# Two-group attention layer followed by a routed expert layer

A Trainium2 kernel in raw Bass, and a series of changes to it. Each change is traced through the code, then its result is given.

The kernel first computes two groups of attention heads for 256 tokens, then routes every token to four of 32 experts and runs the experts in slots of 64 tokens. Each turn of the final loop handles two slots, `n = i * 2 + b`: SP loads weights into `GU` and `DN`, Pool picks the slot's expert in `select`, VectorE builds `sel` and `selG`, and TensorE gathers tokens, multiplies by the weights and scatters results. ScalarE copies the transposed gates from `ps_b` to `GT` and each slot's result from `ps_a` to `y_sb`. TensorE adds slot n - 1 with `scatter(1 - b, False)` in the middle of slot n, then gathers for slot n + 1. Semaphore counts alone order the engines: step lists such as `POOL` before the loop, and counters such as `gu_used`, `xet_done`, `gt_ready` and `y_ready` inside it.

## The inputs

The reference program's inputs, by name, type and shape:

~~~text
x: float32 [1, 256, 1024]
attn_norm_g: float32 [1, 1024]
w_in: float32 [1, 1024, 2112]
a_q_norm_g: float32 [1, 64]
a_k_norm_g: float32 [1, 64]
rel_bias: float32 [32, 8]
q_a_norm_g: float32 [1, 256]
w_q_b: float32 [1, 256, 768]
kv_a_norm_g: float32 [1, 256]
w_kv_b: float32 [1, 256, 1024]
b_q_norm_g: float32 [1, 192]
b_k_norm_g: float32 [1, 192]
w_out: float32 [1, 1024, 1024]
ffn_norm_g: float32 [1, 1024]
router_w: float32 [1, 1024, 32]
router_b: float32 [1, 32]
w_gate_up: float32 [1, 32, 1024, 2048]
b_gate_up: float32 [1, 32, 2048]
w_down: float32 [1, 32, 1024, 1024]
b_down: float32 [1, 32, 1024]
~~~

## The kernel

This version passes the check below. Parts that the changes do not touch are left out, as marked.

~~~python
from contextlib import ExitStack
import numpy as np
import concourse.bass as bass
from concourse import mybir
F32 = mybir.dt.float32
I32 = mybir.dt.int32
ALU = mybir.AluOpType
ACT = mybir.ActivationFunctionType
AX = mybir.AxisListType.X
P = 128
SEQ, D = 256, 1024
TT = SEQ // P
KD = D // P
HALF = 512
A_HEADS, A_DIM, A_WIDTH = 8, 64, 512
B_HEADS, NOPE, ROPE, V_DIM = 4, 128, 64, 128
QK_DIM = NOPE + ROPE
LORA = 256
C_COL = 3 * A_WIDTH
KPE_COL = C_COL + 2 * LORA
IN_W = KPE_COL + ROPE
EXPERTS, TOP_K, FF = 32, 4, 1024
LIMIT, ALPHA = 7.0, 1.702
EPS = 1e-6
BUCKETS, MAX_DIST = 32, 2048
NEG = -1e30
LOW = -3e38
SLOT = 64
MAX_MORE = 16
MORE = MAX_MORE + 2
SLOTS = EXPERTS + MORE
GAIN_DMAS = 13
NCHUNK, DCHUNK = 4, 2
def constants():
    eye = np.eye(P, dtype=np.float32)
    iota = np.tile(np.arange(64, dtype=np.float32), (P, 1))
# ... lines 37 to 46 left out
    slot_expert = np.tile(np.arange(EXPERTS, dtype=np.float32), (P, 1))
# ... lines 48 to 56 left out
    c_rel = np.concatenate([onehot, np.tile(lnc, (BUCKETS, 1))], 1)
    return np.ascontiguousarray(c_all, np.float32), np.ascontiguousarray(c_rel, np.float32)
C_ALL_W = 2 * P + 64 + P + P + 2 * P + TT * ROPE * 2 + 1 + EXPERTS
class Steps:
    def __init__(self, sem, names):
        self.sem, self.names, self.next = sem, list(names), 0
        assert len(set(self.names)) == len(self.names)
    def at(self, name):
        return self.names.index(name) + 1
    def done(self, name, instruction):
        assert self.names[self.next] == name, (self.names[self.next], name)
        self.next += 1
        instruction.then_inc(self.sem, 1)
def layer_kernel(nc, x, attn_norm_g, w_in, a_q_norm_g, a_k_norm_g, rel_bias, q_a_norm_g, w_q_b, kv_a_norm_g,
                 w_kv_b, b_q_norm_g, b_k_norm_g, w_out, ffn_norm_g, router_w, router_b, w_gate_up, b_gate_up,
                 w_down, b_down, c_all, c_rel, out):
    with ExitStack() as ctx:
        def sb(name, shape, dt=F32):
            return ctx.enter_context(nc.sbuf_tensor(name, shape, dt))
        def sem(name):
            return ctx.enter_context(nc.semaphore(name))
        ring = sb("ring", [P, 2 * KD * 2 * FF])
        dring = sb("dring", [P, KD * D])
        GU = [ring[:, b * KD * 2 * FF:(b + 1) * KD * 2 * FF].rearrange("p (k n) -> p k n", k=KD) for b in range(2)]
        DN = dring[:, :].rearrange("p (k n) -> p k n", k=KD)
# ... lines 82 to 101 left out
        dram_bias = nc.dram_tensor("dram_bias", (A_HEADS, 384), F32)
        def cut(t, at, n):
            return t[:, at:at + n]
# ... lines 105 to 117 left out
        T = ring[:, KD * 2 * FF:]
        t0 = 0
        def tcut(n):
            nonlocal t0
            t0 += n
            return T[:, t0 - n:t0]
# ... lines 124 to 152 left out
        def scut(n):
            nonlocal s0
            s0 += n
            return st[:, s0 - n:s0]
# ... lines 157 to 170 left out
        def rcut(n):
            nonlocal r0
            r0 += n
            return rt[:, r0 - n:r0]
# ... lines 175 to 179 left out
        R = mt[:, 0:1024]
# ... lines 181 to 194 left out
        hT = mt[:, 2560:3072]
        y_sb = mt[:, 3072:3584]
        GT = [mt[:, 3584:3840], mt[:, 3840:4096]]
        sel = [mt[:, 4096 + 128 * b:4224 + 128 * b].rearrange("p (t j) -> p t j", t=TT) for b in range(2)]
# ... lines 199 to 203 left out
        bank = [ctx.enter_context(nc.psum_tensor(f"bank{i}", [P, HALF], F32)) for i in range(8)]
# ... lines 205 to 226 left out
        jobs += [(f"mT{t}{g}", "act", f"mT{t}{g}") for t in range(2) for g in range(2)]
        jobs += [(f"oP{t}{g}", "dve", f"oP{t}{g}") for t in range(2) for g in range(2)]
        jobs += [(f"hT{t}{g}", "dve", f"hT{t}{g}") for t in range(2) for g in range(2)]
        jobs += [("lg0", "dve", "lg0"), ("lg1", "dve", "lg1")]
        jobs += [("rank0", "dve", "pos0"), ("rank1", "dve", "pos1"), ("cnt", "dve", "cnt"), ("cum", "dve", "cum"),
                 ("table", "dve", "table"), ("gateT", "act", "gateT")]
        job_at = {n: i for i, (n, _, _) in enumerate(jobs)}
        pe_steps, dve_steps, act_steps, pool_steps = sem("pe_steps"), sem("dve_steps"), sem("act_steps"), sem("pool_steps")
        PE = Steps(pe_steps, [n for n, _, _ in jobs] + ["y_start"])
        ACTS = Steps(act_steps,
                     ["sqx0", "sqx1"]
                     + [f"{n}{t}" for t in range(2) for n in ("pC", "pE", "sqc", "sqc_b", "sqe")]
                     + ["pK0", "pK1"] + [f"band{g}" for g in range(4)]
                     + [f"{n}{t}" for t in range(2) for n in ("qba", "qbb", "kva", "kvb", "sqq", "sqk", "pQ", "sqa")]
                     + ["pV0", "pV1"]
                     + [f"{n}{t}" for t in range(2) for n in ("tnk", "trq", "trk", "tak")]
                     + [f"e{t}{h}" for t in range(2) for h in range(12)]
                     + [f"P1{g}" for g in range(0, 6, 2)]
                     + [f"mT{t}{g}" for t in range(2) for g in range(2)]
                     + ["sq2_0", "sq2_1", "exp0", "exp1", "gateT"])
        DVE = Steps(dve_steps,
                    ["rx0", "rx1", "gains", "ga", "gb", "rel"]
                    + [f"xT{t}{g}" for t in range(2) for g in range(2)]
                    + ["rc0", "rc1"]
                    + ["cT0", "cT1"]
                    + [f"{n}{t}" for t in range(2) for n in ("sumq", "rq", "sumk", "addk", "rk", "sumA", "rAq", "rAk", "nscale", "kpe", "kscale")]
                    + [f"{n}{t}" for t in range(2) for n in ("tnq", "taq")]
                    + [x for n, (t, hs) in heads_of.items() if t == 0 for x in [f"{n}{h}" for h in hs]] + ["max0"]
                    + [x for n, (t, hs) in heads_of.items() if t == 1 for x in [f"{n}{h}" for h in hs]] + ["max1"]
                    + ["rden0", "P00", "P01", "P02", "vA0", "vB0", "rden1", "P11", "P13", "P15", "vA1", "vB1"]
                    + ["oP00", "oP01", "r20", "hn0", "oP10", "oP11", "r21", "hn1"]
                    + [f"hT{t}{g}" for t in range(2) for g in range(2)]
                    + ["low", "low4", "first0"]
                    + [f"{n}{t}" for t in range(2) for n in ("lg", "max8_", "top", "nm1_", "rep", "mask")]
                    + ["cnt", "x1", "x2", "x3", "cum", "td", "tge", "tlt", "tA", "tR", "tE", "table", "first_m", "first", "slots_e", "main_e", "pairsum", "turns"]
                    + [f"{n}{t}" for t in range(2) for n in ("gm", "gden", "grd", "gate")]
                    + ["posr0", "pos0", "posr1", "pos1"])
        POOL = Steps(pool_steps,
                     ["half", "px0", "px1", "pc0", "pc1"]
                     + [f"{n}{t}" for t in range(2) for n in ("gk", "kc", "ks1", "ks2", "kadd")]
                     + [f"{n}{t}" for t in range(2) for n in ("gq", "qc", "qs1", "qs2", "qadd", "pq", "pk", "pa")]
                     + ["p20", "p21", "zero_G", "zero_b"])
        ld = {n: sem("ld_" + n) for n in ("x0", "x1", "gains", "const", "wC", "wK", "wQ", "wV", "lora", "rel", "small", "wout",
                                          "bias_a", "b_gu", "b_dn")}
        st_bias = sem("st_bias")
        st_out = sem("st_out")
        gu_loaded = [[sem(f"gu_loaded{b}{c}") for c in range(NCHUNK)] for b in range(2)]
        dn_loaded = [sem(f"dn_loaded{c}") for c in range(DCHUNK)]
        gu_used, dn_used = sem("gu_used"), sem("dn_used")
        select_steps, sel_ready = sem("select_steps"), sem("sel_ready")
        xet_done, xet_ready = sem("xet_done"), sem("xet_ready")
        gt_done, gt_ready = sem("gt_done"), sem("gt_ready")
        gate_ready, up_ready, upgate_ready = sem("gate_ready"), sem("up_ready"), sem("upgate_ready")
        sig_ready, h_ready = sem("sig_ready"), sem("h_ready")
        t_done, hT_ready = sem("t_done"), sem("hT_ready")
        y_ready, y_final, out_ready = sem("y_ready"), sem("y_final"), sem("out_ready")
        SEL_OPS = 3
        def fill(t, c):
            return t[:, c * (KD // NCHUNK):(c + 1) * (KD // NCHUNK), :]
        def gu_dram(e, c):
            rows = D // NCHUNK
            w = w_gate_up[e] if isinstance(e, int) else w_gate_up[bass.ds(e, 1)].rearrange("a d f -> (a d) f")
            return w[c * rows:(c + 1) * rows, :].rearrange("(k p) f -> p k f", p=P)
        def dn_dram(e, c):
            rows = FF // DCHUNK
            w = w_down[e] if isinstance(e, int) else w_down[bass.ds(e, 1)].rearrange("a d f -> (a d) f")
            return w[c * rows:(c + 1) * rows, :].rearrange("(k p) f -> p k f", p=P)
        def dn_fill(c):
            return DN[:, c * (KD // DCHUNK):(c + 1) * (KD // DCHUNK), :]
        block = ctx.enter_context(nc.Block())
        @block.sync
        def _(sp):
            w_rows = w_in[0].rearrange("(k p) n -> p k n", p=P)
            sp.dma_start(xs[:, 0, :], x[0, 0:P, :]).then_inc(ld["x0"], 16)
            sp.dma_start(ca[:, :], c_all[:, :]).then_inc(ld["const"], 16)
            sp.dma_start(xs[:, 1, :], x[0, P:SEQ, :]).then_inc(ld["x1"], 16)
            sp.dma_start(w_in_sb[:, :, C_COL:C_COL + 512], w_rows[:, :, C_COL:C_COL + 512]).then_inc(ld["wC"], 16)
            sp.dma_start(w_kpe[:, :, :], w_rows[:, :, KPE_COL:KPE_COL + ROPE]).then_inc(ld["wC"], 16)
            sp.dma_start(w_in_sb[:, :, 512:1024], w_rows[:, :, 512:1024]).then_inc(ld["wK"], 16)
            sp.dma_start(wqb, w_q_b[0].rearrange("(k p) n -> p k n", p=P)).then_inc(ld["lora"], 16)
            sp.dma_start(wkvb, w_kv_b[0].rearrange("(k p) n -> p k n", p=P)).then_inc(ld["lora"], 16)
            sp.dma_start(w_in_sb[:, :, 0:512], w_rows[:, :, 0:512]).then_inc(ld["wQ"], 16)
            sp.dma_start(w_in_sb[:, :, 1024:1536], w_rows[:, :, 1024:1536]).then_inc(ld["wV"], 16)
            sp.dma_start(w_out_sb[:, :, :], w_out[0].rearrange("(k p) n -> p k n", p=P)).then_inc(ld["wout"], 16)
            sp.wait_ge(pe_steps, PE.at("pV1"))
            for c in range(NCHUNK):
                sp.dma_start(fill(GU[0], c), gu_dram(0, c)).then_inc(gu_loaded[0][c], 16)
            sp.wait_ge(pe_steps, PE.at("oP11"))
            for c in range(DCHUNK):
                sp.dma_start(dn_fill(c), dn_dram(0, c)).then_inc(dn_loaded[c], 16)
            for c in range(NCHUNK):
                sp.dma_start(fill(GU[1], c), gu_dram(1, c)).then_inc(gu_loaded[1][c], 16)
            for c in range(DCHUNK):
                sp.wait_ge(dn_used, c + 1)
                sp.dma_start(dn_fill(c), dn_dram(1, c)).then_inc(dn_loaded[c], 16)
            sp.wait_ge(dve_steps, DVE.at("turns"))
            n_turns = sp.value_load(turns[0:1, 0:1], min_val=EXPERTS // 2, max_val=(EXPERTS + MAX_MORE) // 2)
            with sp.Fori(1, n_turns) as i:
                for b in range(2):
                    e = sp.value_load(slot_e[0:1, bass.ds(i * 2 + b, 1)], min_val=0, max_val=EXPERTS - 1)
                    for c in range(NCHUNK):
                        sp.wait_ge(gu_used, (i * 2 + (b - 2)) * NCHUNK + c + 1)
                        sp.dma_start(fill(GU[b], c), gu_dram(e, c)).then_inc(gu_loaded[b][c], 16)
                    for c in range(DCHUNK):
                        sp.wait_ge(dn_used, (i * 2 + (b - 1)) * DCHUNK + c + 1)
                        sp.dma_start(dn_fill(c), dn_dram(e, c)).then_inc(dn_loaded[c], 16)
            for t in range(TT):
                sp.wait_ge(out_ready, 2 * t + 2)
                sp.dma_start(out[0, t * P:(t + 1) * P, :], y_out[:, t, :]).then_inc(st_out, 16)
            sp.wait_ge(st_out, 32)
        @block.tensor
        def _(pe):
            def begin(name):
                n = job_at[name]
                if n >= 8:
                    _, engine, step = jobs[n - 8]
                    if engine == "dve":
                        pe.wait_ge(dve_steps, DVE.at(step))
                    else:
                        pe.wait_ge(act_steps, ACTS.at(step))
                return bank[n % 8]
# ... lines 348 to 361 left out
            def project(name, t, w, n):
                b = begin(name)
                pe.wait_ge(dve_steps, DVE.at(f"xT{t}1"))
                for k in range(KD):
                    last = nc.tensor.matmul(b[:, 0:n], xT[:, k, t * P:(t + 1) * P], w[:, k, :], start=k == 0, stop=k == KD - 1)
                PE.done(name, last)
            def latent(t):
                pe.wait_ge(dve_steps, DVE.at(f"cT{t}"))
                for name, k0, w, n0, n in (("qba", 0, wqb, 0, 384), ("qbb", 0, wqb, 384, 384), ("kva", 2, wkvb, 0, 512), ("kvb", 2, wkvb, 512, 512)):
                    b = begin(f"{name}{t}")
                    for k in range(2):
                        last = nc.tensor.matmul(b[:, 0:n], cT[:, k0 + k, t * P:(t + 1) * P], w[:, k, n0:n0 + n], start=k == 0, stop=k == 1)
                    PE.done(f"{name}{t}", last)
# ... lines 375 to 400 left out
            def turn(name, blocks, rows=P):
                b = begin(name)
                for j, src in enumerate(blocks):
                    last = nc.tensor.transpose(b[0:rows, j * P:(j + 1) * P], src, ident)
                PE.done(name, last)
            for t in range(TT):
# ... lines 407 to 409 left out
                turn(f"tnk{t}", [kvb[:, t, h, 0:NOPE] for h in range(B_HEADS)])
                pe.wait_ge(pool_steps, POOL.at(f"qadd{t}"))
                turn(f"trq{t}", [sq[:, 1024 + t * 512:1024 + t * 512 + 256].rearrange("p (h r) -> p h r", h=4)[:, h, :] for h in range(4)], ROPE)
                pe.wait_ge(dve_steps, DVE.at(f"kscale{t}"))
# ... lines 414 to 431 left out
            def value(h, key_tile):
                if h < A_HEADS:
                    return pr[:, key_tile, 1024 + h * A_DIM:1024 + (h + 1) * A_DIM]
                return kvb[:, key_tile, h - A_HEADS, NOPE:NOPE + V_DIM]
# ... lines 436 to 510 left out
                    last = nc.tensor.matmul(y_acc[t][h][:, :], gateT[:, t * P:(t + 1) * P], b_dn[:, h * HALF:(h + 1) * HALF],
                                            start=True, stop=False, skip_group_check=True)
            PE.done("y_start", last)
            def gather(b, ready):
                pe.wait_ge(sel_ready, ready)
                for k in range(KD):
                    for t in range(TT):
                        last = nc.tensor.matmul(ps_a[:, k * SLOT:(k + 1) * SLOT], hn[:, t, k * P:(k + 1) * P], sel[b][:, t, :],
                                                start=t == 0, stop=t == TT - 1)
                last.then_inc(xet_done, 1)
                for t in range(TT):
                    last = nc.tensor.transpose(ps_b[:, t * P:(t + 1) * P], selG[b][:, t].rearrange("p d j -> p (d j)"), ident)
                last.then_inc(gt_done, 1)
            def scatter(b, stop):
                for t in range(TT):
                    for h in range(2):
                        last = nc.tensor.matmul(y_acc[t][h][:, :], GT[b][64 * h:64 * h + 64, t * P:(t + 1) * P],
                                                y_sb[64 * h:64 * h + 64, :], start=False, stop=stop, skip_group_check=True)
                return last
            gather(0, 1)
            pe.wait_ge(pool_steps, POOL.at("zero_b"))
            pe.wait_ge(ld["b_gu"], 16)
            n_turns = pe.value_load(turns[0:1, 0:1], min_val=EXPERTS // 2, max_val=(EXPERTS + MAX_MORE) // 2)
            with pe.Fori(0, n_turns) as i:
                for b in range(2):
                    n = i * 2 + b
                    pe.wait_ge(xet_ready, n + 1)
                    for u, ps in enumerate((ps_gate, ps_up)):
                        for h in range(2):
                            nc.tensor.matmul(ps[64 * h:64 * h + 64, :], onehot[b], b_gu[:, u * FF + h * HALF:u * FF + (h + 1) * HALF],
                                             start=True, stop=False)
                    for c in range(NCHUNK):
                        pe.wait_ge(gu_loaded[b][c], (i + 1) * 16)
                        for k in range(c * KD // NCHUNK, (c + 1) * KD // NCHUNK):
                            for u, ps in enumerate((ps_gate, ps_up)):
                                for h in range(2):
                                    last = nc.tensor.matmul(ps[64 * h:64 * h + 64, :], xeT[b][:, k * SLOT:(k + 1) * SLOT],
                                                            GU[b][:, k, u * FF + h * HALF:u * FF + (h + 1) * HALF],
                                                            start=False, stop=k == KD - 1)
                        last.then_inc(gu_used, 1)
                        if c == 1:
                            pe.wait_ge(y_ready, n + 1)
                            pe.wait_ge(gt_ready, n + 1)
                            scatter(1 - b, False)
                            gather(1 - b, n + 2)
                    pe.wait_ge(h_ready, n + 1)
                    pe.wait_ge(gt_ready, n + 2)
                    for c in range(4):
                        last = nc.tensor.transpose(ps_b[:, c * P:(c + 1) * P], h_sb[:, c * P:(c + 1) * P], ident)
                    last.then_inc(t_done, 1)
                    pe.wait_ge(hT_ready, n + 1)
                    pe.wait_ge(xet_ready, n + 2)
                    for c in range(DCHUNK):
                        pe.wait_ge(dn_loaded[c], (n + 1) * 16)
                        for k in range(c * KD // DCHUNK, (c + 1) * KD // DCHUNK):
                            o = (k % 4) * P + (k // 4) * SLOT
                            for h in range(2):
                                last = nc.tensor.matmul(ps_a[64 * h:64 * h + 64, :], hT[:, o:o + SLOT], DN[:, k, h * HALF:(h + 1) * HALF],
                                                        start=k == 0, stop=k == KD - 1)
                        last.then_inc(dn_used, 1)
            pe.wait_ge(y_ready, n_turns * 2 + 1)
            scatter(1, True).then_inc(y_final, 1)
        @block.scalar
        def _(act):
            def own(name):
                act.wait_ge(act_steps, ACTS.at(name))
            for r, (g, n) in enumerate(((attn_norm_g, 8), (ffn_norm_g, 8), (q_a_norm_g, 2), (kv_a_norm_g, 2))):
                at = (0, 8, 16, 18)[r]
                act.dma_start(gr[at:at + n, :], g[0].rearrange("(k p) -> k p", p=P)).then_inc(ld["gains"], 16)
            act.dma_start(gr[20:21, 0:64], a_q_norm_g[0:1, :]).then_inc(ld["gains"], 16)
            act.dma_start(gr[20:21, 64:128], a_q_norm_g[0:1, :]).then_inc(ld["gains"], 16)
            act.dma_start(gr[21:22, 0:64], a_k_norm_g[0:1, :]).then_inc(ld["gains"], 16)
            act.dma_start(gr[21:22, 64:128], a_k_norm_g[0:1, :]).then_inc(ld["gains"], 16)
            act.dma_start(gr[22:23, :], b_q_norm_g[0:1, 0:NOPE]).then_inc(ld["gains"], 16)
            act.dma_start(gr[23:24, :], b_k_norm_g[0:1, 0:NOPE]).then_inc(ld["gains"], 16)
            act.dma_start(gq_rope[:, :], b_q_norm_g[0:1, NOPE:QK_DIM].to_broadcast([P, ROPE])).then_inc(ld["gains"], 16)
            act.dma_start(gk_rope[:, :], b_k_norm_g[0:1, NOPE:QK_DIM].to_broadcast([P, ROPE])).then_inc(ld["gains"], 16)
            act.dma_start(router_bias[:, :], router_b[0:1, :].to_broadcast([P, EXPERTS])).then_inc(ld["gains"], 16)
            act.dma_start(w_router[:, :, :], router_w[0].rearrange("(k p) e -> p k e", p=P)).then_inc(ld["small"], 16)
            act.dma_start(rel_tab, c_rel[:, :]).then_inc(ld["rel"], 16)
            act.dma_start(rel_sb, rel_bias[:, :]).then_inc(ld["rel"], 16)
            for t in range(TT):
                act.wait_ge(ld[f"x{t}"], 16)
                ACTS.done(f"sqx{t}", nc.scalar.activation(sq[:, 0:D], xs[:, t, :], ACT.Square, scale=float(D) ** -0.5, accum_out=r_x[:, t:t + 1]))
                own(f"sqx{t}")
            act.wait_ge(dve_steps, DVE.at("rel"))
            act.dma_start(dram_bias[:, :], rel_rev).then_inc(st_bias, 16)
            def scaled(name, o, n, r):
                act.wait_ge(pe_steps, PE.at(name))
                ACTS.done(name, nc.scalar.activation(o, bank[job_at[name] % 8][:, 0:n], ACT.Copy, scale=r))
            for t in range(TT):
                act.wait_ge(pool_steps, POOL.at(f"px{t}"))
                scaled(f"pC{t}", pr[:, t, C_COL:C_COL + 512], 512, r_x[:, t:t + 1])
                scaled(f"pE{t}", pr[:, t, KPE_COL:IN_W], ROPE, r_x[:, t:t + 1])
                own(f"pE{t}")
                for g, n in ((0, "sqc"), (1, "sqc_b")):
                    ACTS.done(f"{n}{t}", nc.scalar.activation(sq[:, 0:LORA], pr[:, t, C_COL + g * LORA:C_COL + (g + 1) * LORA], ACT.Square,
                                                              scale=float(LORA) ** -0.5, accum_out=r_c[:, t, g:g + 1]))
                    own(f"{n}{t}")
                ACTS.done(f"sqe{t}", nc.scalar.activation(sq[:, 0:ROPE], pr[:, t, KPE_COL:IN_W], ACT.Square, accum_out=s_kpe[:, t:t + 1]))
                own(f"sqe{t}")
            act.wait_ge(st_bias, 16)
            act.dma_start(hankel.rearrange("p (h k) -> p h k", h=A_HEADS), bass.AP(dram_bias, 0, [[1, P], [384, A_HEADS], [1, SEQ]])).then_inc(ld["bias_a"], 16)
            for t in range(TT):
                scaled(f"pK{t}", pr[:, t, 512:1024], 512, r_x[:, t:t + 1])
            for g in range(4):
                act.wait_ge(pe_steps, PE.at(f"band{g}"))
                ACTS.done(f"band{g}", nc.scalar.activation(bias_a[:, 2 * g:2 * g + 2, :].rearrange("p h k -> p (h k)"),
                                                           bank[job_at[f"band{g}"] % 8][:, :], ACT.Copy))
            for t in range(TT):
                act.wait_ge(pool_steps, POOL.at(f"pc{t}"))
                q_flat = qb[:, t].rearrange("p h n -> p (h n)")
                k_flat = kvb[:, t].rearrange("p h n -> p (h n)")
                scaled(f"qba{t}", q_flat[:, 0:384], 384, r_c[:, t, 0:1])
                scaled(f"qbb{t}", q_flat[:, 384:768], 384, r_c[:, t, 0:1])
                scaled(f"kva{t}", k_flat[:, 0:512], 512, r_c[:, t, 1:2])
                scaled(f"kvb{t}", k_flat[:, 512:1024], 512, r_c[:, t, 1:2])
                own(f"qbb{t}")
                if t:
                    act.wait_ge(dve_steps, DVE.at(f"sumk{t - 1}"))
                    act.wait_ge(dve_steps, DVE.at(f"sumA{t - 1}"))
                ACTS.done(f"sqq{t}", nc.scalar.activation(sqw[:, 0:768], q_flat, ACT.Square))
                own(f"kvb{t}")
                ACTS.done(f"sqk{t}", nc.scalar.activation(sqw[:, 768:1280].rearrange("p (h n) -> p h n", h=4), kvb[:, t, :, 0:NOPE], ACT.Square))
                scaled(f"pQ{t}", pr[:, t, 0:512], 512, r_x[:, t:t + 1])
                own(f"pQ{t}")
                if t:
                    act.wait_ge(dve_steps, DVE.at(f"sumA{t - 1}"))
                ACTS.done(f"sqa{t}", nc.scalar.activation(sq[:, 0:1024], pr[:, t, 0:1024], ACT.Square))
            for t in range(TT):
                scaled(f"pV{t}", pr[:, t, 1024:1536], 512, r_x[:, t:t + 1])
            def copied(name, o, i):
                act.wait_ge(pe_steps, PE.at(name))
                ACTS.done(name, nc.scalar.activation(o, i, ACT.Copy))
            def of(name, rows=P):
                return bank[job_at[name] % 8][0:rows, :].rearrange("p (h t) -> p h t", h=4)
# ... lines 647 to 670 left out
            copied("gateT", gateT, bank[job_at["gateT"] % 8][0:EXPERTS, 0:SEQ])
            act.wait_ge(pool_steps, POOL.at("zero_b"))
            act.dma_start(b_gu[0:EXPERTS, :], b_gate_up[0]).then_inc(ld["b_gu"], 16)
            act.wait_ge(gt_done, 1)
            nc.scalar.activation(GT[0], ps_b[:, 0:SEQ], ACT.Copy).then_inc(gt_ready, 1)
            n_turns = act.value_load(turns[0:1, 0:1], min_val=EXPERTS // 2, max_val=(EXPERTS + MAX_MORE) // 2)
            with act.Fori(0, n_turns) as i:
                for b in range(2):
                    n = i * 2 + b
                    act.wait_ge(gt_done, n + 2)
                    nc.scalar.activation(GT[1 - b], ps_b[:, 0:SEQ], ACT.Copy).then_inc(gt_ready, 1)
                    act.wait_ge(gate_ready, n + 1)
                    nc.scalar.activation(h_sb, g_sb, ACT.Sigmoid, scale=ALPHA).then_inc(sig_ready, 1)
                    act.wait_ge(dn_used, (n + 1) * DCHUNK)
                    nc.scalar.activation(y_sb, ps_a[:, :], ACT.Copy).then_inc(y_ready, 1)
        @block.vector
        def _(dve):
            V = nc.vector
            def own(name):
                dve.wait_ge(dve_steps, DVE.at(name))
            def ps(name, rows=P):
                dve.wait_ge(pe_steps, PE.at(name))
                return bank[job_at[name] % 8][0:rows, :]
            def mean(name, r, add, times):
                DVE.done(name, V.tensor_scalar(r, r, add, times, ALU.add, ALU.mult))
            for t in range(TT):
                dve.wait_ge(act_steps, ACTS.at(f"sqx{t}"))
                mean(f"rx{t}", r_x[:, t:t + 1], EPS, 1.0)
            DVE.done("gains", V.tensor_copy(gains[:, :], ps("gains")[:, 0:24]))
            own("gains")
# ... lines 701 to 703 left out
            def with_gain(name, o, at, n=4):
                src = ps(name)[:, 0:512].rearrange("p (k t) -> p k t", k=4)
                g = gains[:, at:at + 4].unsqueeze(2).to_broadcast([P, 4, P])
                DVE.done(name, V.tensor_tensor(o, src, g, ALU.mult))
# ... lines 708 to 715 left out
            for t in range(TT):
# ... lines 717 to 730 left out
                kn = kvb[:, t, :, 0:NOPE]
                dve.wait_ge(pool_steps, POOL.at(f"pk{t}"))
                DVE.done(f"nscale{t}", V.tensor_tensor(kn, kn, r_k[:, t, :].unsqueeze(2).to_broadcast([P, 4, NOPE]), ALU.mult))
                dve.wait_ge(pool_steps, POOL.at(f"kadd{t}"))
                kr = sq[:, 1280 + t * 512:1536 + t * 512].rearrange("p (h r) -> p h r", h=4)
                DVE.done(f"kpe{t}", V.tensor_tensor(kr, k_rot[:, t, :].unsqueeze(1).to_broadcast([P, 4, ROPE]),
                                                    r_k[:, t, :].unsqueeze(2).to_broadcast([P, 4, ROPE]), ALU.mult))
                kk = pr[:, t, 512:1024].rearrange("p (h n) -> p h n", h=8)
                dve.wait_ge(pool_steps, POOL.at(f"pa{t}"))
                DVE.done(f"kscale{t}", V.tensor_tensor(kk, kk, r_a[:, t, 8:16].unsqueeze(2).to_broadcast([P, 8, A_DIM]), ALU.mult))
            for t in range(TT):
# ... lines 742 to 757 left out
            def copied(name, o):
                DVE.done(name, V.tensor_copy(o, ps(name)))
            def outputs(t):
                for name, h0, nh, w, c0 in ((f"vA{t}", 0, 8, A_DIM, 0), (f"vB{t}", 8, 4, V_DIM, A_WIDTH)):
                    DVE.done(name, V.tensor_tensor(mixed[:, t, c0:c0 + 512].rearrange("p (h n) -> p h n", h=nh),
                                                   ps(name).rearrange("p (h n) -> p h n", h=nh),
                                                   den[:, t, h0:h0 + nh].unsqueeze(2).to_broadcast([P, nh, w]), ALU.mult))
# ... lines 765 to 776 left out
            for t in range(TT):
# ... lines 778 to 781 left out
                mean(f"r2{t}", r_2[:, t:t + 1], EPS, 1.0)
                dve.wait_ge(pool_steps, POOL.at(f"p2{t}"))
                DVE.done(f"hn{t}", V.tensor_scalar(hn[:, t, :], xs[:, t, :], r_2[:, t:t + 1], None, ALU.mult))
            for t in range(TT):
# ... lines 786 to 802 left out
            E = EXPERTS
# ... lines 804 to 847 left out
            def select(b, steps):
                dve.wait_ge(select_steps, steps)
                for t in range(TT):
                    V.tensor_scalar(sel[b][:, t, :], iota, rel_pos[b][:, t:t + 1], None, ALU.is_equal)
                    last = V.tensor_scalar(selG[b][:, t], iota.unsqueeze(1).to_broadcast([P, 2, SLOT]), rel_pos[b][:, t:t + 1],
                                           slot_gate[b][:, t:t + 1], ALU.is_equal, ALU.mult)
                last.then_inc(sel_ready, 1)
            def take_tokens(b):
                V.tensor_tensor(xeT[b].rearrange("p (k j) -> p k j", k=KD), ps_a[:, :].rearrange("p (k j) -> p k j", k=KD),
                                ffn_gain, ALU.mult).then_inc(xet_ready, 1)
            dve.wait_ge(pe_steps, PE.at("y_start"))
            select(0, SEL_OPS)
            dve.wait_ge(xet_done, 1)
            take_tokens(0)
            n_turns = dve.value_load(turns[0:1, 0:1], min_val=EXPERTS // 2, max_val=(EXPERTS + MAX_MORE) // 2)
            with dve.Fori(0, n_turns) as i:
                for b in range(2):
                    n = i * 2 + b
                    select(1 - b, (n + 2) * SEL_OPS)
                    dve.wait_ge(xet_done, n + 2)
                    take_tokens(1 - b)
                    dve.wait_ge(gu_used, (n + 1) * NCHUNK)
                    V.tensor_scalar(g_sb, ps_gate[:, :], LIMIT, None, ALU.min).then_inc(gate_ready, 1)
                    V.tensor_scalar(u_sb, ps_up[:, :], LIMIT, -LIMIT, ALU.min, ALU.max).then_inc(up_ready, 1)
# ... lines 872 to 885 left out
        def _(pool):
            G = nc.gpsimd
            def own(name):
                pool.wait_ge(pool_steps, POOL.at(name))
            def rotate(kind, t, o, scratch, cos, sin):
                POOL.done(f"{kind}c{t}", G.tensor_tensor(scratch[0], o, cos, ALU.mult))
                POOL.done(f"{kind}s1{t}", G.tensor_tensor(scratch[1][..., 0:32], o[..., 32:64], sin[..., 0:32], ALU.mult))
                POOL.done(f"{kind}s2{t}", G.tensor_tensor(scratch[1][..., 32:64], o[..., 0:32], sin[..., 32:64], ALU.mult))
                own(f"{kind}s2{t}")
                return G.tensor_tensor(o, scratch[0], scratch[1], ALU.add)
            def root(name, r, n, made):
                pool.wait_ge(dve_steps, DVE.at(made))
                POOL.done(name, G.tensor_tensor(r, r, minus_half[:, :].to_broadcast([P, n]), ALU.pow))
            POOL.done("half", G.memset(minus_half[:, :], -0.5))
            own("half")
            for t in range(TT):
                root(f"px{t}", r_x[:, t:t + 1], 1, f"rx{t}")
            for t in range(TT):
                root(f"pc{t}", r_c[:, t, :], 2, f"rc{t}")
            pool.wait_ge(ld["const"], 16)
            pool.wait_ge(ld["gains"], 16 * GAIN_DMAS)
            for t in range(TT):
                k = k_rot[:, t, :]
                pool.wait_ge(act_steps, ACTS.at(f"pE{t}"))
                POOL.done(f"gk{t}", G.tensor_tensor(k, pr[:, t, KPE_COL:IN_W], gk_rope[:, :], ALU.mult))
                own(f"gk{t}")
                last = rotate("k", t, k, (rs0[:, 0, :], rs1[:, 0, :]), cos2[:, t, :], sin2[:, t, :])
                POOL.done(f"kadd{t}", last)
                own(f"kadd{t}")
            for t in range(TT):
                q = sq[:, 1024 + t * 512:1280 + t * 512].rearrange("p (h r) -> p h r", h=4)
                pool.wait_ge(act_steps, ACTS.at(f"qbb{t}"))
                POOL.done(f"gq{t}", G.tensor_tensor(q, qb[:, t, :, NOPE:QK_DIM], gq_rope[:, :].unsqueeze(1).to_broadcast([P, 4, ROPE]), ALU.mult))
                own(f"gq{t}")
                last = rotate("q", t, q, (rs0[:, :, :], rs1[:, :, :]), cos2[:, t, :].unsqueeze(1).to_broadcast([P, 4, ROPE]),
                              sin2[:, t, :].unsqueeze(1).to_broadcast([P, 4, ROPE]))
                POOL.done(f"qadd{t}", last)
                own(f"qadd{t}")
                root(f"pq{t}", r_q[:, t, :], 4, f"rq{t}")
                root(f"pk{t}", r_k[:, t, :], 4, f"rk{t}")
                root(f"pa{t}", r_a[:, t, :], 16, f"rAk{t}")
            for t in range(TT):
                root(f"p2{t}", r_2[:, t:t + 1], 1, f"r2{t}")
            pool.wait_ge(dve_steps, DVE.at("lg1"))
            G.memset(y_sb, 0.0).then_inc(y_ready, 1)
            POOL.done("zero_G", G.memset(GT[1], 0.0))
            POOL.done("zero_b", G.memset(b_gu, 0.0))
            def select(b, n):
                e = pool.value_load(slot_e[0:1, bass.ds(n, 1)] if not isinstance(n, int) else slot_e[0:1, n:n + 1], min_val=0, max_val=EXPERTS - 1)
                first = slot_first[:, bass.ds(n, 1)] if not isinstance(n, int) else slot_first[:, n:n + 1]
                G.tensor_tensor(rel_pos[b].unsqueeze(2), pos[:, :, bass.ds(e, 1)], first.unsqueeze(1).to_broadcast([P, TT, 1]),
                                ALU.subtract).then_inc(select_steps, 1)
                G.tensor_copy(slot_gate[b].unsqueeze(2), gate[:, :, bass.ds(e, 1)]).then_inc(select_steps, 1)
                G.tensor_copy(onehot[b], ident[:, bass.ds(e, 1)].to_broadcast([P, SLOT])).then_inc(select_steps, 1)
            pool.wait_ge(dve_steps, DVE.at("pos1"))
            select(0, 0)
            n_turns = pool.value_load(turns[0:1, 0:1], min_val=EXPERTS // 2, max_val=(EXPERTS + MAX_MORE) // 2)
            with pool.Fori(0, n_turns) as i:
                for b in range(2):
                    pool.wait_ge(xet_done, i * 2 + b + 1)
                    select(1 - b, i * 2 + b + 1)
_INS = ['x', 'attn_norm_g', 'w_in', 'a_q_norm_g', 'a_k_norm_g', 'rel_bias', 'q_a_norm_g', 'w_q_b', 'kv_a_norm_g', 'w_kv_b',
        'b_q_norm_g', 'b_k_norm_g', 'w_out', 'ffn_norm_g', 'router_w', 'router_b', 'w_gate_up', 'b_gate_up', 'w_down', 'b_down']
def kernel(**inputs):
    import numpy as _np
    import concourse.bacc as _bacc
    from concourse import mybir as _mybir
    from concourse.bass_utils import run_bass_kernel_spmd as _run
    nc = _bacc.Bacc("TRN2", target_bir_lowering=False, num_devices=1, dynamic_dma_scratch_size=1024)
    c_all, c_rel = constants()
    arrays, args = {}, []
    for name, a in [(n, inputs[n]) for n in _INS] + [("c_all", c_all), ("c_rel", c_rel)]:
        a = _np.ascontiguousarray(a)
        arrays[f"in_{name}_dram"] = a
        args.append(nc.dram_tensor(f"in_{name}_dram", a.shape, _mybir.dt.from_np(a.dtype), kind="ExternalInput").ap())
    args.append(nc.dram_tensor("out_0_dram", (1, SEQ, D), _mybir.dt.float32, kind="ExternalOutput").ap())
    for i, name in enumerate(_INS):
        if name in ("w_gate_up", "w_down"):
            args[i] = args[i][0]
    layer_kernel(nc, *args)
    r = _run(nc, [arrays], core_ids=[0])
    return r.results[0]["out_0_dram"]
~~~

## The check

Each version is built for the chip and then run in the instruction-level simulator with its race detector on. The run must end, and the outputs must be finite and agree with the reference within bounds. A version can fail by a data race (a PSUM bank conflict among them), a semaphore race, a deadlock, NaN or inf, wrong values, a read of memory that it has not written, or a refusal by the build. The simulator fills memory that was never written with NaN and refuses most reads of bytes that still belong to an earlier tile.

## Change 1, to the kernel above

~~~diff
--- before.py
+++ after.py
@@ -942,7 +942,7 @@
             n_turns = pool.value_load(turns[0:1, 0:1], min_val=EXPERTS // 2, max_val=(EXPERTS + MAX_MORE) // 2)
             with pool.Fori(0, n_turns) as i:
                 for b in range(2):
-                    pool.wait_ge(xet_done, i * 2 + b + 1)
+                    pool.wait_ge(gu_used, (i * 2 + b) * NCHUNK)
                     select(1 - b, i * 2 + b + 1)
 _INS = ['x', 'attn_norm_g', 'w_in', 'a_q_norm_g', 'a_k_norm_g', 'rel_bias', 'q_a_norm_g', 'w_q_b', 'kv_a_norm_g', 'w_kv_b',
         'b_q_norm_g', 'b_k_norm_g', 'w_out', 'ffn_norm_g', 'router_w', 'router_b', 'w_gate_up', 'b_gate_up', 'w_down', 'b_down']
~~~

The Pool loop now waits on `gu_used` at `(i * 2 + b) * NCHUNK`, where it waited on `xet_done`, before it runs `select(1 - b, ...)`. Two things are to be checked: whether every read of the old `rel_pos[1 - b]`, `slot_gate[1 - b]` and `onehot[1 - b]` has ended when that wait passes, and whether `gu_used` reaches each count without needing the `select` that waits for it.

Write n for `i * 2 + b`. `select(1 - b, n + 1)` overwrites what was made for slot n - 1. TensorE reads that `onehot` in the bias matmuls at the head of slot n - 1, ahead of the slot's four `last.then_inc(gu_used, 1)`; matmuls complete in program order, as the TensorE page of the Trainium skill states. VectorE reads that `rel_pos` and `slot_gate` in the `select` that brings `sel_ready` to n, and TensorE waits for that count in the gather for slot n - 1, before the slot begins. A count of 4n includes all four chunks of slot n - 1, so the old reads have ended. At n = 0 buffer 1 has had no reader.

Increment 4n comes from chunk 3 of slot n - 1. Before it TensorE passes a gather that waits for `sel_ready` n + 1, which needs Pool's selection for slot n, made one pass earlier. The selection waiting for 4n is the one for slot n + 1, so no circle forms.

Verdict: it passes the check.

Result: the version passed the check.

## Change 2, on top of change 1

~~~diff
--- before.py
+++ after.py
@@ -265,7 +265,7 @@
                      ["half", "px0", "px1", "pc0", "pc1"]
                      + [f"{n}{t}" for t in range(2) for n in ("gk", "kc", "ks1", "ks2", "kadd")]
                      + [f"{n}{t}" for t in range(2) for n in ("gq", "qc", "qs1", "qs2", "qadd", "pq", "pk", "pa")]
-                     + ["p20", "p21", "zero_G", "zero_b"])
+                     + ["p20", "p21", "zero_y", "zero_G", "zero_b"])
         ld = {n: sem("ld_" + n) for n in ("x0", "x1", "gains", "const", "wC", "wK", "wQ", "wV", "lora", "rel", "small", "wout",
                                           "bias_a", "b_gu", "b_dn")}
         st_bias = sem("st_bias")
@@ -549,7 +549,7 @@
                                                             start=False, stop=k == KD - 1)
                         last.then_inc(gu_used, 1)
                         if c == 1:
-                            pe.wait_ge(y_ready, n + 1)
+                            pe.wait_ge(y_ready, n)
                             pe.wait_ge(gt_ready, n + 1)
                             scatter(1 - b, False)
                             gather(1 - b, n + 2)
@@ -568,7 +568,7 @@
                                 last = nc.tensor.matmul(ps_a[64 * h:64 * h + 64, :], hT[:, o:o + SLOT], DN[:, k, h * HALF:(h + 1) * HALF],
                                                         start=k == 0, stop=k == KD - 1)
                         last.then_inc(dn_used, 1)
-            pe.wait_ge(y_ready, n_turns * 2 + 1)
+            pe.wait_ge(y_ready, n_turns * 2)
             scatter(1, True).then_inc(y_final, 1)
         @block.scalar
         def _(act):
@@ -927,7 +927,7 @@
             for t in range(TT):
                 root(f"p2{t}", r_2[:, t:t + 1], 1, f"r2{t}")
             pool.wait_ge(dve_steps, DVE.at("lg1"))
-            G.memset(y_sb, 0.0).then_inc(y_ready, 1)
+            POOL.done("zero_y", G.memset(y_sb, 0.0))
             POOL.done("zero_G", G.memset(GT[1], 0.0))
             POOL.done("zero_b", G.memset(b_gu, 0.0))
             def select(b, n):
~~~

The memset of `y_sb` now signals a new Pool step `zero_y` in place of `y_ready`, and both TensorE waits on `y_ready` drop by one. Two things are to be checked: whether the zeroing of `y_sb` is ordered before its first read by `scatter` and first write by ScalarE, and whether the lowered `y_ready` counts stand for the finished copy of the slot that each `scatter` adds.

`POOL` now ends in `"zero_y", "zero_G", "zero_b"`, the order in which the three memsets are issued, so the assertion in `done` holds. `POOL.at("zero_b")` is the length of the list, and `pool_steps` reaches it only when every Pool step has signalled, `zero_y` included. TensorE waits for that count before its loop, ahead of the first `scatter`. ScalarE waits for it before it loads `b_gu`, ahead of its first copy into `y_sb`. Both accesses follow the zeroing.

`y_ready` now rises only through `nc.scalar.activation(y_sb, ps_a[:, :], ACT.Copy)`, and the copy of slot m makes m + 1. In slot n TensorE waits for n, so slots 0 to n - 1 are copied and `scatter(1 - b, False)` adds slot n - 1. In slot 0 it waits for 0 and reads the zeros. After the loop `n_turns * 2` counts every copy. Slot n's copy waits for `dn_used`, which TensorE raises to that count after this `scatter`, so `y_sb` is not overwritten early.

Verdict: it passes the check.

Result: the version passed the check.

## Change 3, to the kernel above

~~~diff
--- before.py
+++ after.py
@@ -549,8 +549,8 @@
                                                             start=False, stop=k == KD - 1)
                         last.then_inc(gu_used, 1)
                         if c == 1:
-                            pe.wait_ge(y_ready, n + 1)
-                            pe.wait_ge(gt_ready, n + 1)
+                            pe.wait_ge(y_ready, n)
+                            pe.wait_ge(gt_ready, n)
                             scatter(1 - b, False)
                             gather(1 - b, n + 2)
                     pe.wait_ge(h_ready, n + 1)
@@ -568,7 +568,7 @@
                                 last = nc.tensor.matmul(ps_a[64 * h:64 * h + 64, :], hT[:, o:o + SLOT], DN[:, k, h * HALF:(h + 1) * HALF],
                                                         start=k == 0, stop=k == KD - 1)
                         last.then_inc(dn_used, 1)
-            pe.wait_ge(y_ready, n_turns * 2 + 1)
+            pe.wait_ge(y_ready, n_turns * 2)
             scatter(1, True).then_inc(y_final, 1)
         @block.scalar
         def _(act):
@@ -599,7 +599,7 @@
                 act.wait_ge(pe_steps, PE.at(name))
                 ACTS.done(name, nc.scalar.activation(o, bank[job_at[name] % 8][:, 0:n], ACT.Copy, scale=r))
             for t in range(TT):
-                act.wait_ge(pool_steps, POOL.at(f"px{t}"))
+                act.wait_ge(dve_steps, DVE.at(f"rx{t}"))
                 scaled(f"pC{t}", pr[:, t, C_COL:C_COL + 512], 512, r_x[:, t:t + 1])
                 scaled(f"pE{t}", pr[:, t, KPE_COL:IN_W], ROPE, r_x[:, t:t + 1])
                 own(f"pE{t}")
~~~

TensorE's `y_ready` waits and its in-loop `gt_ready` wait drop by one, and ScalarE waits for `rx{t}` instead of `px{t}` before its first scaled copies. Two things are to be checked: whether `y_sb` and `GT[1 - b]` hold the previous slot's finished data when `scatter` reads them, and whether `r_x` holds its final value when `pC{t}` and `pE{t}` use it as scale.

`y_ready` gets one increment from `G.memset(y_sb, 0.0)` and one from each copy into `y_sb`. In slot n a count of n is the memset and slots 0 to n - 2, while `scatter(1 - b, False)` needs slot n - 1: a fault from slot 1 on. From slot 1 on `GT[1 - b]` is increment n of `gt_ready` and is complete, but in slot 0 the wait for 0 lets `gather(1, 2)` write `ps_b` under ScalarE's first copy into `GT[0]`. Both faults lie in the expert loop.

`r_x[:, t:t + 1]` is made in place by three engines: `sqx{t}` on ScalarE, `rx{t}` on VectorE, which adds `EPS`, and `px{t}` on Pool, which raises it to the power -0.5. `root` releases `px{t}` on `dve_steps` at `rx{t}`, and ScalarE now waits for that same count. Pool's write and the read of `r_x` as scale in `pC0` are left unordered. These copies run in the attention part, before the expert loop, so this race is met first.

Verdict: it fails with a data race.

Result: the version failed with a data race.

~~~text
RaceCondition: Single-core race (core 0)
READ(st) without proper synchronization with prior op WRITE(st) which is Pool instruction #7, but this READ is only synchronized with Pool instructions through #4.
Prior Instruction I-1607 :  PL TensorTensor wait:S[dve_steps]>=1 out=[dt.float32@st_set:[[256, 128], [1, 1]]] in=[dt.float32@st_set:[[256, 128], [1, 1]], dt.float32@minus_half_set:[[1, 128], [1, 1]]] op=AluOpType.pow  update:S[pool_steps]++1
Current Instruction I-1062 : ACT Activation wait:S[pe_steps]>=7 out=[dt.float32@ring_set+17920:[[32768, 128], [1, 512]]] in=[dt.float32@bank6_set:[[512, 128], [1, 512]], 0, dt.float32@st_set:[[256, 128], [1, 1]], 0] func=ActivationFunctionType.Copy  update:S[act_steps]++1
~~~

## Change 4, on top of change 2

~~~diff
--- before.py
+++ after.py
@@ -550,7 +550,7 @@
                         last.then_inc(gu_used, 1)
                         if c == 1:
                             pe.wait_ge(y_ready, n)
-                            pe.wait_ge(gt_ready, n + 1)
+                            pe.wait_ge(gt_ready, n)
                             scatter(1 - b, False)
                             gather(1 - b, n + 2)
                     pe.wait_ge(h_ready, n + 1)
~~~

The `gt_ready` wait that TensorE makes after the second weight chunk drops from `n + 1` to `n`. Two things are to be checked: whether `GT[1 - b]` holds the data that `scatter(1 - b, False)` needs in every slot, and whether ScalarE has finished reading `ps_b` into `GT[b]` in every slot before the transposes of `gather(1 - b, n + 2)` overwrite it.

In slot 0 `GT[1]` holds the zeros of `zero_G`, which TensorE's wait for `POOL.at("zero_b")` covers. In slot n >= 1, `GT[1 - b]` is increment n of `gt_ready`: ScalarE's copy into `GT[0]` before its loop is the first, and the copy of pass m is number m + 2. A wait for n covers it, so the operand of `scatter` is ready.

`gather(1 - b, n + 2)` transposes into `ps_b`, whose previous gather ScalarE reads for increment n + 1. For n >= 1 TensorE already waited for n + 1 in slot n - 1, before the `h_sb` transposes. Slot 0 has no slot before it, and its wait is now for 0. `ld["b_gu"]` gives no cover, because ScalarE starts that DMA ahead of the copy into `GT[0]`; `xet_ready` and `sel_ready` are VectorE's counts.

TensorE can therefore write the bank of `ps_b` while ScalarE reads it for `GT[0]`. The PSUM page of the Trainium skill says the hardware neither arbitrates nor stalls such a pair but raises a collision error.

Verdict: it fails with a data race.

Result: the version failed with a data race.

~~~text
PsumBankConflict: PSUM bank conflict (core 0): PE WRITE(bank7) and the earlier Activation READ(bank7) both use PSUM bank 7, partitions 0-31, and nothing orders them: the earlier instruction is Activation instruction #101 and engine PE is only synchronized with Activation instructions through #99. Two engines may not access one 2048-byte PSUM bank within the same 32-partition quadrant at the same time, reads included and whether or not their bytes overlap (here partitions 0-127 on Activation and 0-127 on PE): the bank is one single-ported RAM per partition and the hardware does not arbitrate. On trn2 the NEFF runs to completion and NRT reports TRAINIUM_NC_ERROR_TYPE_PSUM_COLLISION (NRT_EXEC_COMPLETED_WITH_ERR, code 1004), a colliding read can return corrupted data and a colliding Activation or DVE write is mostly dropped; measured for every pairing of a PE write, an Activation read or write and a DVE read or write in one block, clean across quadrants and across banks. Order the two with a semaphore wait, or put them on different banks. (neuron-cc's scheduler fences such pairs, in a pass concourse does not run; Tile serializes the accesses to each PSUM bank.)
[cut]
~~~

## Change 5, on top of change 1

~~~diff
--- before.py
+++ after.py
@@ -549,7 +549,7 @@
                                                             start=False, stop=k == KD - 1)
                         last.then_inc(gu_used, 1)
                         if c == 1:
-                            pe.wait_ge(y_ready, n + 1)
+                            pe.wait_ge(y_ready, n)
                             pe.wait_ge(gt_ready, n + 1)
                             scatter(1 - b, False)
                             gather(1 - b, n + 2)
@@ -568,7 +568,7 @@
                                 last = nc.tensor.matmul(ps_a[64 * h:64 * h + 64, :], hT[:, o:o + SLOT], DN[:, k, h * HALF:(h + 1) * HALF],
                                                         start=k == 0, stop=k == KD - 1)
                         last.then_inc(dn_used, 1)
-            pe.wait_ge(y_ready, n_turns * 2 + 1)
+            pe.wait_ge(y_ready, n_turns * 2)
             scatter(1, True).then_inc(y_final, 1)
         @block.scalar
         def _(act):
~~~

Both TensorE waits on `y_ready`, in the loop and before the last `scatter`, drop by one, while the memset of `y_sb` is left as it was. Two things are to be checked: whether each lowered count implies that ScalarE has written the slot's `y_sb` that `scatter` reads, and whether ScalarE has finished reading `ps_a` before `gather(1 - b, n + 2)` writes it again.

`G.memset(y_sb, 0.0)` still carries `.then_inc(y_ready, 1)`, so ScalarE's copy of slot m is increment m + 2. In slot 1 TensorE waits for `y_ready` 1, which the memset supplies alone. Its `gt_ready` wait for 2 is met by ScalarE's slot-0 copy into `GT[1]`, which stands ahead of the slot-0 copy into `y_sb`. That later copy waits for `dn_used` 2, from TensorE's last down matmuls of slot 0. `scatter(0, False)` in slot 1 therefore reads `y_sb` with the write of slot 0's result unordered against it: a data race. The wait after the loop is short in the same way, since `n_turns * 2` is the memset and all copies but the last.

ScalarE's copy takes its input from `ps_a`, and `gather(0, 3)` writes `ps_a` right after that `scatter`. The short `y_ready` count guards this read too, so it is also uncovered. `scatter` comes first in TensorE's program, so the race on `y_sb` is met first.

Verdict: it fails with a data race.

Result: the version failed with a data race.

~~~text
RaceCondition: Single-core race (core 0)
READ(mt) without proper synchronization with prior op WRITE(mt) which is Activation instruction #104, but this READ is only synchronized with Activation instructions through #103.
Prior Instruction I-1239 : ACT Activation wait:S[dn_used]>=R[Activation_tmp_1236] out=[dt.float32@mt_set+3072:[[7040, 128], [1, 512]]] in=[dt.float32@bank6_set:[[512, 128], [1, 512]], 0, 1, 0] func=ActivationFunctionType.Copy  update:S[y_ready]++1
Current Instruction I-954 :  PE Matmult wait:S[gt_ready]>=R[PE_tmp_862] out=[dt.float32@bank0_set:[[512, 128], [1, 512]]] in=[dt.float32@mt_set+3072:[[7040, 64], [1, 512]], dt.float32@mt_set+3584:[[7040, 64], [1, 128]]] start_tensor_calc=False stop_tensor_calc=False tile_size=(64, 128) tile_position=(0, 0) 
~~~

## Change 6, to the kernel above

~~~diff
--- before.py
+++ after.py
@@ -568,7 +568,7 @@
                                 last = nc.tensor.matmul(ps_a[64 * h:64 * h + 64, :], hT[:, o:o + SLOT], DN[:, k, h * HALF:(h + 1) * HALF],
                                                         start=k == 0, stop=k == KD - 1)
                         last.then_inc(dn_used, 1)
-            pe.wait_ge(y_ready, n_turns * 2 + 1)
+            pe.wait_ge(y_ready, n_turns * 2)
             scatter(1, True).then_inc(y_final, 1)
         @block.scalar
         def _(act):
~~~

The `y_ready` wait before the closing `scatter(1, True)` drops from `n_turns * 2 + 1` to `n_turns * 2`, and the in-loop wait is kept. Two things are to be checked: whether `GT[1]` holds the last slot's gated selection when that `scatter` reads it, and whether `y_ready` at the new count implies that ScalarE has written the last slot's result to `y_sb`.

The last slot has b = 1. Its gates are transposed by `gather(1, ...)` one slot earlier, and ScalarE copies them into `GT[1]` on its second-last pass. With `n_turns` at 16 there are 32 slots, and that copy is `gt_ready` increment 32. TensorE waits for 32 and then 33 in the last slot, and ScalarE's last pass writes `GT[0]`. `GT[1]` is complete and stays so.

`y_ready` receives 33 increments: the memset of `y_sb` and 32 copies. In the last slot, n = 31, TensorE has already waited for `n + 1`, which is 32. The closing wait for `n_turns * 2` is also 32, so it holds nothing back. Count 32 is the memset and the copies of slots 0 to 30.

ScalarE's copy of slot 31 is released by `dn_used` 64, raised by TensorE's last down matmuls. TensorE goes from those matmuls straight to `scatter(1, True)`. The reads of `y_sb` there and ScalarE's write of `y_sb` are unordered, which is a data race; reads that come first take slot 30's result under slot 31's gates.

Verdict: it fails with a data race.

Result: the version failed with a data race.

~~~text
RaceCondition: Single-core race (core 0)
WRITE(mt) without proper synchronization with prior op READ(mt) which is PE instruction #2888, but this WRITE is only synchronized with PE instructions through #2885.
Prior Instruction I-1032 :  PE Matmult out=[dt.float32@bank2_set:[[512, 128], [1, 512]]] in=[dt.float32@mt_set+3072:[[7040, 64], [1, 512]], dt.float32@mt_set+3968:[[7040, 64], [1, 128]]] start_tensor_calc=False stop_tensor_calc=True tile_size=(64, 128) tile_position=(0, 0) 
Current Instruction I-1249 : ACT Activation wait:S[dn_used]>=R[Activation_tmp_1246] out=[dt.float32@mt_set+3072:[[7040, 128], [1, 512]]] in=[dt.float32@bank6_set:[[512, 128], [1, 512]], 0, 1, 0] func=ActivationFunctionType.Copy  update:S[y_ready]++1
~~~

## Change 7, to the kernel above

~~~diff
--- before.py
+++ after.py
@@ -549,7 +549,7 @@
                                                             start=False, stop=k == KD - 1)
                         last.then_inc(gu_used, 1)
                         if c == 1:
-                            pe.wait_ge(y_ready, n + 1)
+                            pe.wait_ge(y_ready, n)
                             pe.wait_ge(gt_ready, n + 1)
                             scatter(1 - b, False)
                             gather(1 - b, n + 2)
~~~

The in-loop `y_ready` wait before `scatter(1 - b, False)` drops from `n + 1` to `n`, and the wait after the loop is kept. Two things are to be checked: whether the copy of the previous slot into `y_sb` is complete when that `scatter` reads it, and whether ScalarE's read of `ps_a` for that copy ends before `gather(1 - b, n + 2)` overwrites `ps_a`.

`y_ready` counts the Pool memset of `y_sb` first and then one copy per slot, so after the copy of slot m it stands at m + 2. `scatter(1 - b, False)` in slot n adds slot n - 1 and needs a count of n + 1. A wait for n leaves that copy out. Slot 0 reads only zeros, but in slot 1 the memset alone satisfies the wait for 1. `gt_ready` at 2 marks ScalarE's slot-0 copy into `GT[1]`, issued before it waits for `dn_used` 2 to write slot 0's result. TensorE's `scatter(0, False)` thus reads `y_sb` while ScalarE's write of it is still unordered, and the two race.

`ps_a` is the source of that ScalarE copy, and `gather(0, 3)` overwrites it directly after the `scatter`. The same count of 1 is too low to show that the read of `ps_a` has ended, a second fault. TensorE issues `scatter` before `gather`, so `y_sb` is met first. The kept wait after the loop comes too late for either.

Verdict: it fails with a data race.

Result: the version failed with a data race.

~~~text
RaceCondition: Single-core race (core 0)
READ(mt) without proper synchronization with prior op WRITE(mt) which is Activation instruction #104, but this READ is only synchronized with Activation instructions through #103.
Prior Instruction I-1241 : ACT Activation wait:S[dn_used]>=R[Activation_tmp_1238] out=[dt.float32@mt_set+3072:[[7040, 128], [1, 512]]] in=[dt.float32@bank6_set:[[512, 128], [1, 512]], 0, 1, 0] func=ActivationFunctionType.Copy  update:S[y_ready]++1
Current Instruction I-954 :  PE Matmult wait:S[gt_ready]>=R[PE_tmp_862] out=[dt.float32@bank0_set:[[512, 128], [1, 512]]] in=[dt.float32@mt_set+3072:[[7040, 64], [1, 512]], dt.float32@mt_set+3584:[[7040, 64], [1, 128]]] start_tensor_calc=False stop_tensor_calc=False tile_size=(64, 128) tile_position=(0, 0) 
~~~

## Change 8, on top of change 2

~~~diff
--- before.py
+++ after.py
@@ -549,7 +549,7 @@
                                                             start=False, stop=k == KD - 1)
                         last.then_inc(gu_used, 1)
                         if c == 1:
-                            pe.wait_ge(y_ready, n)
+                            pe.wait_ge(y_ready, n + 1)
                             pe.wait_ge(gt_ready, n + 1)
                             scatter(1 - b, False)
                             gather(1 - b, n + 2)
~~~

The in-loop `y_ready` wait before `scatter(1 - b, False)` rises from `n` to `n + 1`, with the memset of `y_sb` still signalling `zero_y`. Two things are to be checked: whether `y_ready` can reach `n + 1` without work that TensorE issues only after this wait, and whether the unchanged final wait at `n_turns * 2` covers the last copy into `y_sb`.

With the memset on `zero_y`, only ScalarE's copies into `y_sb` raise `y_ready`, one per slot. In slot 0 TensorE now waits for 1 after chunk 1. The increment is ScalarE's slot-0 copy, but ScalarE first stands at `act.wait_ge(gt_done, n + 2)`, which is 2. `gt_done` is 1 from `gather(0, 1)`; the second increment is in `gather(1, 2)`, behind TensorE's wait. The copy also needs `dn_used` 2, raised later in slot 0. TensorE waits for ScalarE with `y_ready` at 0, and ScalarE waits for TensorE with `gt_done` at 1.

The others stop behind TensorE. VectorE has made its selection and waits for `xet_done` 2 with 1. Pool's second pass waits for `gu_used` 4 with 2. SP waits for `dn_used` 1 with 0. The circle has no exit.

After the loop, `n_turns * 2` equals the number of copies, so that count covers the last one. TensorE never leaves slot 0 to reach it.

Verdict: it deadlocks.

Result: the version deadlocked.

~~~text
DeadlockException: Deadlock detected!
simulate(): machine quiescent with 7 timeline(s) still parked — deadlock:
  Core 0: ACT waits for PE, PE waits for ACT.
  The program has branches, so an instruction said to be still to come may never run.
  Core 0: ACT is stuck at I-1231 (Activation, kernel.py:681): gt_done (Sem137) is 1 and must be >= 2. PE I-882 (Matmult, kernel.py:522) would add 1, but comes 23 instructions after I-857, where PE is stuck; 1 more instruction would add to it.
  Core 0: PE is stuck at I-857 (EventSemaphore, just before kernel.py:527): y_ready (Sem146) is 0 and must be >= 1. ACT I-1239 (Activation, kernel.py:685) would add 1, but comes 5 instructions after I-1231, where ACT is stuck; 1 more instruction would add to it.
[cut]
~~~

## Change 9, on top of change 2

~~~diff
--- before.py
+++ after.py
@@ -942,7 +942,7 @@
             n_turns = pool.value_load(turns[0:1, 0:1], min_val=EXPERTS // 2, max_val=(EXPERTS + MAX_MORE) // 2)
             with pool.Fori(0, n_turns) as i:
                 for b in range(2):
-                    pool.wait_ge(gu_used, (i * 2 + b) * NCHUNK)
+                    pool.wait_ge(xet_done, i * 2 + b + 1)
                     select(1 - b, i * 2 + b + 1)
 _INS = ['x', 'attn_norm_g', 'w_in', 'a_q_norm_g', 'a_k_norm_g', 'rel_bias', 'q_a_norm_g', 'w_q_b', 'kv_a_norm_g', 'w_kv_b',
         'b_q_norm_g', 'b_k_norm_g', 'w_out', 'ffn_norm_g', 'router_w', 'router_b', 'w_gate_up', 'b_gate_up', 'w_down', 'b_down']
~~~

The Pool loop waits on `xet_done` at `i * 2 + b + 1` again, in place of `gu_used`, before `select(1 - b, ...)`. Two things are to be checked: whether that count implies that TensorE's earlier matmuls on `onehot[1 - b]` have ended, and whether it implies that VectorE has finished reading the old `rel_pos[1 - b]` and `slot_gate[1 - b]`.

Write n for `i * 2 + b`. `xet_done` n + 1 sits on the last token matmul of the gather for slot n. For n >= 1 TensorE issues that gather inside slot n - 1, at `c == 1`, after the bias matmuls that read `onehot[1 - b]`. The TensorE page of the Trainium skill states that matmuls complete in program order, so the count implies that those reads have ended. At n = 0 the gather is `gather(0, 1)`, and buffer 1 has had no reader.

VectorE reads the old `rel_pos[1 - b]` and `slot_gate[1 - b]` in its `select` for slot n - 1, which brings `sel_ready` to n. The gather for slot n waits for `sel_ready` n + 1, signalled by the next `select` in VectorE's strict FIFO queue. The older reads lie before it and have ended.

The gather for slot n needs Pool's selection for slot n, made on pass n - 1, or before the loop for slot 0. Pass n makes the selection for slot n + 1, so no pass waits for its own work.

Verdict: it passes the check.

Result: the version passed the check.
